# A change to a kernel

A Trainium2 kernel in raw Bass. Each change is traced through the code before it is run; then its result is given, and at the end why.

## The inputs

From the reference program:

~~~python
D_MODEL = 1024
BATCH = 1
SEQ = 256
DEPTH = 1
ATT_PATTERNS = ((128, 1), (512, 4), (2048, 16))
N_ATT_GROUPS = 3
HEADS_PER_GROUP = 4
ATT_HEADS = N_ATT_GROUPS * HEADS_PER_GROUP
HEAD_DIM = 64
ATT_WIDTH = ATT_HEADS * HEAD_DIM
ATT_OUT_WIDTH = HEADS_PER_GROUP * HEAD_DIM
REL_BUCKETS = 32
REL_MAX_DIST = 2048
RWKV_HEADS = 8
RWKV_HEAD_DIM = 64
RWKV_WIDTH = RWKV_HEADS * RWKV_HEAD_DIM
DECAY_LORA = 64
ICLR_LORA = 64
GATE_LORA = 160
RWKV_SHIFT_WIDTH = 3 * RWKV_WIDTH + DECAY_LORA + ICLR_LORA + GATE_LORA
GN_EPS = 64e-5
N_BRANCHES = 2
IN_WIDTH = 3 * ATT_WIDTH + RWKV_SHIFT_WIDTH + N_BRANCHES * D_MODEL
N_EXPERT_GROUPS = 4
EXPERTS_PER_GROUP = 8
N_EXPERTS = N_EXPERT_GROUPS * EXPERTS_PER_GROUP
TOP_K = 2
D_EXPERT = 512
ROW_BLOCK = 256
NORM_EPS = 1e-6
NEG_INF = -1e30
DEPTH_2 = 2
D_MIX = D_MODEL
N_GROUPS = 4
GROUP_WIDTH = D_MIX // N_GROUPS
N_HEADS_GROUP = GROUP_WIDTH // HEAD_DIM
CONF_KERNEL = 31
SHORT_KERNEL = 3
FFN_KERNEL = 3
D_FF = 2816
BLOCK_Q = 128
def setup_inputs(seed=0):
    out = dict(first_inputs(seed))
    for name, value in second_inputs(seed + 1).items():
        if name != "x":
            out[name + "_2"] = value
    return out
def setup_inputs(seed=0):
    import zlib
    import numpy as np
    out = dict(_drawn_inputs(seed))
    spreads = {}
    factors = {'rwkv_ln_b': 3.449, 'b_expert_router': 2.835, 'conf_dw_b_2': 2.773, 'conf_ln_b_2': 6.32}
    for name, (base, spread) in spreads.items():
        noise = np.random.default_rng([zlib.crc32(name.encode()), seed]).standard_normal(out[name].shape)
        drawn = base * np.exp(spread * noise) if base else spread * noise
        out[name] = jnp.asarray(drawn.astype(out[name].dtype))
    for name, factor in factors.items():
        out[name] = (out[name] * factor).astype(out[name].dtype)
    return out
~~~

## The kernel

This version passes the check below. Parts that the changes do not touch are left out, as marked.

~~~python
import math
from contextlib import ExitStack
import numpy as np
import concourse.bass as bass
from concourse import mybir
class Shared:
    pass
ALU = mybir.AluOpType
ACT = mybir.ActivationFunctionType
AX = mybir.AxisListType.X
F32 = mybir.dt.float32
F32R = mybir.dt.float32r
I32 = mybir.dt.int32
P = 128
SEQ = 256
TT = SEQ // P
# ... lines 17 to 21 left out
HEAD = 64
# ... lines 23 to 29 left out
SLOTS = 32
OVER = 16
SUB = 64
# ... lines 33 to 37 left out
REC_BANKS = 6
# ... lines 39 to 42 left out
def constants():
    s, t = np.arange(P)[:, None], np.arange(P)[None, :]
    same = s // SUB == t // SUB
# ... lines 46 to 50 left out
    row, col = np.arange(P)[:, None] % SUB, np.arange(SUB)[None, :]
# ... lines 52 to 57 left out
    decay = -math.exp(-0.5)
# ... lines 59 to 85 left out
    at, cols, w = {}, [], 0
    for name, a in f.items():
        at[name] = (w, a.shape[1])
        cols.append(np.asarray(a, np.float32))
        w += a.shape[1]
    return np.ascontiguousarray(np.concatenate(cols, axis=1)), at
# ... lines 92 to 96 left out
    for row in range(32):
# ... lines 98 to 121 left out
def clear_bank_semaphores(nc, m):
    ids = sorted(s.num for s in m.filled + m.drained)
    assert ids == list(range(ids[0], ids[0] + len(ids)))
    spent = sorted(s.num for s in m.spent)
    assert not spent or spent == list(range(spent[0], spent[0] + len(spent)))
    m.spent = []
    with nc.Block() as block:
        @block.gpsimd
        def _(pool):
            pool.sem_clear(range(ids[0], ids[-1] + 1))
            if spent:
                pool.sem_clear(range(spent[0], spent[-1] + 1))
# ... lines 134 to 142 left out
        self.nc, self.at = nc, at
# ... lines 144 to 171 left out
        mm = pe.matmul(m.ps[:, REC_BANKS + j, 0:SEQ], m.w_slots[g % 2][:, k, j * P:(j + 1) * P], m.hT[:, k, :],
                       start=(k == 0), stop=(k == KC - 1))
# ... lines 174 to 194 left out
def take_gates(act, m, first, last):
    for half in range(first, last):
        act.wait_ge(m.gate_done, half + 1)
        g, j = divmod(half, 2)
        act.activation(m.sig[g][:, j, :], m.ps[:, REC_BANKS + j, 0:SEQ], ACT.Sigmoid).then_inc(m.gate_taken, 1)
def piece_shape(i):
    return (2, 1024) if i == 0 else (4, 512) if i < 3 else (KC, 256)
def load_mix_piece(sp, m, a, i):
# ... lines 203 to 206 left out
    dst = m.w_slots[s][:, :, :].rearrange("p c n -> p (c n)").rearrange("p (c n) -> p c n", c=n)
    sp.dma_start(dst, src).then_inc(m.w_landed[s], 16)
# ... lines 209 to 213 left out
    uses, at = [0] * BANKS, {}
    def use(name, b):
        at[name] = (b, uses[b])
# ... lines 217 to 232 left out
    uses, at = [0] * BANKS, {}
    def use(name, b):
        at[name] = (b, uses[b])
# ... lines 236 to 253 left out
def front_part(nc, m, a):
    UNITS = PROJECT_UNITS
    SPLITS = 2
    with ExitStack() as ctx:
        def sem(n):
            return ctx.enter_context(nc.semaphore(n))
# ... lines 260 to 262 left out
        junk, sums, rstd = m.bias[:, 0:8, :], m.bias[:, KC, 0:TT], m.bias[:, KC, TT:2 * TT]
# ... lines 264 to 269 left out
        x_in, const_in, vec_in, table_in = sem("x_in"), sem("const_in"), sem("vec_in"), sem("table_in")
        const_rest = sem("const_rest")
        m.w_slots[2] = ctx.enter_context(nc.sbuf_tensor("w_slot2", [P, KC, 256], F32))
        w_slots, w_landed = m.w_slots, m.w_landed
        filled, drained = m.filled, m.drained
        rows_zero, x_squared, rstd_done, eye_done, h_done, h_hi, h_lo, split_hi, split_lo = (
            sem("rows_zero"), sem("x_squared"), sem("rstd_done"), sem("eye_done"), sem("h_done"), sem("h1_hi"),
            sem("h1_lo"), sem("w1_hi_done"), sem("w1_lo_done"))
        pads_zero, line_out, strip_out, bias_in = sem("pads_zero"), sem("line_out"), sem("strip_out"), sem("bias_in")
        a_square, a_rstd, a_normed = sem("a_square"), sem("a_rstd"), sem("a_normed")
        maxed, exped, probs_done = sem("a_maxed"), sem("a_exped"), sem("a_probs")
        quarters_taken, first_lo = sem("quarters_taken"), sem("w1_first_lo")
        m.spent = [x_in, const_in, vec_in, table_in, const_rest, rows_zero, x_squared, rstd_done, eye_done, h_done, h_hi, h_lo,
                   split_hi, split_lo, pads_zero, line_out, strip_out, bias_in, a_square, a_rstd, a_normed, maxed, exped,
                   probs_done, quarters_taken, first_lo]
# ... lines 285 to 353 left out
        def _(act):
# ... lines 355 to 386 left out
            def att_logs(u):
                b = await_filled(act, ("norm", u))
                act.activation(att_log[:, 2 * u:2 * u + 2, :], m.ps[:, b, :].rearrange("p (c t) -> p c t", c=2),
                               ACT.Ln, bias=m.c("eps"), scale=1.0 / HEAD).then_inc(drained[b], 1)
# ... lines 391 to 449 left out
        def _(pe):
            def free(name):
                b, n = FRONT_AT[name]
                if n:
                    pe.wait_ge(drained[b], n)
                return b
            def half(u, j):
                b = free(("w", u)) if j == 0 else bank(("w", u))
                for part, (w, x) in enumerate(((w_hi, x_hi), (w_hi, x_lo), (w_lo, x_hi))):
                    if j == 0:
                        pe.wait_ge(split_lo if part == 2 else split_hi, u + 1)
                    for k in range(KC):
                        cut = slice(j * P, (j + 1) * P)
                        if 6 <= u < 9:
                            lhs, rhs = x[:, k, cut], w[:, u % SPLITS, k, :]
                        else:
                            lhs, rhs = w[:, u % SPLITS, k, cut], x[:, k, :]
# ... lines 467 to 473 left out
            def first_unit():
                banks = [free(("w", 0)), free("w_first")]
                def chunk(part, k):
                    w, x = ((w_hi, x_hi), (w_lo, x_hi), (w_hi, x_lo))[part]
                    for j in range(2):
                        mm = pe.matmul(m.ps[:, banks[j], 0:SEQ], w[:, 0, k, j * P:(j + 1) * P], x[:, k, :],
                                       start=(part == 0 and k == 0), stop=(part == 2 and k == KC - 1))
                        if part == 2 and k == KC - 1:
                            mm.then_inc(filled[banks[j]], 1)
# ... lines 483 to 570 left out
            pe.transpose(m.ps[:, bank("vec"), 0:P], vec_rows[:, :], m.c("ident")).then_inc(filled[bank("vec")], 1)
# ... lines 572 to 618 left out
                ins = dve.tensor_scalar(scale_eye[:, t * P:(t + 1) * P], m.c("ident"), rstd[:, t:t + 1], None, ALU.mult)
# ... lines 620 to 738 left out
def recurrence_part(nc, m, a):
    PAIRS = 4
    with ExitStack() as ctx:
        def sem(n):
            return ctx.enter_context(nc.semaphore(n))
        sb = Room(nc, m.ring_at)
        def squares(n, k=1):
            return sb(n, [P, 16, k, SUB])
        w_upto, gate, key, o_raw = (sb(n, [P, 8, P]) for n in ("w_upto", "gate", "key", "o_raw"))
# ... lines 748 to 751 left out
        v_room, q_room, g_room, s_room = (sb(n, [P, 8, P]) for n in ("v_tok", "q_T", "g_bd", "state"))
# ... lines 753 to 759 left out
        alpha_kappa, rho_kappa = from_kappa[:, :, 0, :], from_kappa[:, :, 1, :]
        leaf, rest = low[:, :, 0, :], low[:, :, 1, :]
        beta_room, kappa_room, mu_room = sb("beta_z", [P, 16, P]), sb("kappa_z", [P, 16, P]), sb("mu_tok", [P, 16, P])
        def pair(x):
            return x.rearrange("p (c t) -> p c t", c=2)
        rate_sig = rate[:, :, :].rearrange("p (g f) n -> p g (f n)", g=2)
        m.sig = [sig_first[:, 0, :, :], sig_first[:, 1, :, :], pair(m.w_up[:, :]), pair(m.a_up[:, :]),
                 pair(m.g_up[:, 0, :]), pair(m.g_up[:, 1, :]), pair(rate_sig[:, 0, :]), pair(rate_sig[:, 1, :])]
        w_before, w_inv = mu_room[:, 0:8, :], mu_room[:, 8:16, :]
        kk, kk_sq = beta_room[:, 0:8, :], beta_room[:, 8:16, :]
        kk_inv = kappa_room[:, 0:8, :]
        sig_w = kappa_room[:, 8:16, :].rearrange("p (t f) n -> p t (f n)", t=TT)
        tanh_w = q_room[:, 0:2, :].rearrange("p a b -> p (a b)")
        sig_g = q_room[:, 2:6, :].rearrange("p (c t) n -> p c (t n)", c=2)
# ... lines 774 to 785 stand in the diff
        def applied(b):
            return m.ps[:, b, :].rearrange("p (f k d) -> p k f d", f=PAIRS, k=2)
        def rows(c0, c1):
            return m.p_rwkv[:, c0:c1, 1:SEQ + 1]
# ... lines 790 to 808 stand in the diff
        def low_unit(g):
            return beta_unit(g) + 2
        block = ctx.enter_context(nc.Block())
        @block.gpsimd
        def _(pool):
            pool.memset(tanh_w[:, :], 1.0).then_inc(ones_set, 1)
        @block.sync
        def _(sp):
            for g in range(2, WHOLE + 1):
                sp.wait_ge(m.gate_done, 2 * (g - 1))
                load_gate(sp, m, a, g)
            for q in (U_Q, U_Q + 1):
                sp.wait_ge(drained[q % REC_BANKS], q // REC_BANKS + 1)
            load_expert_chunk(sp, m, a, 1)
            b = U_STATE[2] % REC_BANKS
            sp.wait_ge(filled[b], U_STATE[2] // REC_BANKS + 1)
# ... lines 825 to 837 left out
        def _(act):
            act.preload_act_table_set("sigmoid_and_others")
            act.wait_ge(mixed, 3)
            act.wait_ge(ones_set, 1)
            act.activation(tanh_w[0:64, :], m.p_rwkv[0:64, LORA_CHUNK, 1:SEQ + 1], ACT.Tanh).then_inc(lora_act, 1)
            act.activation(sig_g[:, :, :], rows(13, 15), ACT.Sigmoid).then_inc(lora_act, 1)
# ... lines 844 to 846 left out
            for f in range(PAIRS):
# ... lines 848 to 855 left out
            for f in range(PAIRS):
                act.wait_ge(kk_raw, f + 1)
                act.activation(kk_sq[:, 2 * f:2 * f + 2, :], kk[:, 2 * f:2 * f + 2, :], ACT.Square).then_inc(kk_squared, 1)
            for f in range(PAIRS):
                q = U_CUM + f
                act.wait_ge(filled[q % REC_BANKS], q // REC_BANKS + 1)
                src = m.ps[:, q % REC_BANKS, :].rearrange("p (t k n) -> p t k n", t=TT, k=2)
                act.activation(w_upto[:, 2 * f:2 * f + 2, :], src[:, :, 0, :], ACT.Exp)
                act.activation(w_before[:, 2 * f:2 * f + 2, :], src[:, :, 1, :], ACT.Exp)
                act.activation(w_inv[:, 2 * f:2 * f + 2, :], src[:, :, 0, :], ACT.Exp, scale=-1.0
                               ).then_inc(drained[q % REC_BANKS], 1)
            act.wait_ge(clamped, 2)
            act.activation(kk_inv, kk_inv, ACT.Ln)
            act.drain()
            act.activation(kk_inv, kk_inv, ACT.Exp, scale=-0.5).then_inc(rooted, 1)
            def take(q, dst):
                act.wait_ge(filled[q % REC_BANKS], q // REC_BANKS + 1)
                act.activation(dst, m.ps[:, q % REC_BANKS, :], ACT.Copy).then_inc(drained[q % REC_BANKS], 1)
            def take_step(first, out):
                for g in range(4):
                    q = first + g
                    act.wait_ge(filled[q % REC_BANKS], q // REC_BANKS + 1)
                    act.activation(out[:, 4 * g:4 * g + 4, :], m.ps[:, q % REC_BANKS, 0:256].rearrange("p (i n) -> p i n", i=4),
                                   ACT.Copy).then_inc(drained[q % REC_BANKS], 1)
            def take_applied(first):
                for g in range(4):
                    q = first + g
                    act.wait_ge(filled[q % REC_BANKS], q // REC_BANKS + 1)
                    act.activation(mu_of(g), applied(q % REC_BANKS), ACT.Copy).then_inc(drained[q % REC_BANKS], 1)
# ... lines 885 to 900 left out
            for c, cut in enumerate(BLOCKS):
                q = U_O + c
                act.wait_ge(filled[q % REC_BANKS], q // REC_BANKS + 1)
                act.activation(o_raw[:, :, :].rearrange("p (f t) n -> p t f n", t=TT)[:, :, :, cut],
                               m.ps[:, q % REC_BANKS, :].rearrange("p (t f n) -> p t f n", t=TT, f=PAIRS), ACT.Copy
                               ).then_inc(drained[q % REC_BANKS], 1)
# ... lines 907 to 913 left out
            for j in range(2):
                q = U_VAR + j
                act.wait_ge(filled[q % REC_BANKS], q // REC_BANKS + 1)
                act.activation(o_scale[:, 4 * j:4 * j + 4, :], m.ps[:, q % REC_BANKS, :].rearrange("p (c n) -> p c n", c=4),
                               ACT.Ln, bias=m.c("gn_eps"), scale=1.0 / HEAD).then_inc(drained[q % REC_BANKS], 1)
# ... lines 919 to 928 left out
        def _(pe):
            def free(q):
                if q >= REC_BANKS:
                    pe.wait_ge(drained[q % REC_BANKS], q // REC_BANKS)
                return q % REC_BANKS
            def drained_of(q):
                pe.wait_ge(drained[q % REC_BANKS], q // REC_BANKS + 1)
            gate_tiles(pe, m, 0, 12)
            pe.wait_ge(mixed, 3)
# ... lines 938 to 943 left out
            pe.wait_ge(lora_act, 1)
# ... lines 945 to 948 left out
            pe.wait_ge(lora_act, 2)
# ... lines 950 to 964 left out
            for j in range(2):
                pe.wait_ge(kk_squared, 2 * j + 2)
# ... lines 967 to 970 left out
            pe.wait_ge(operands, 4)
            def of_heads(tt, unit, lhs, rhs, width):
                banks = [free(unit(2 * tt + par)) for par in range(2)]
                for f in range(PAIRS):
                    for cut in BLOCKS:
                        for par in range(2):
# ... lines 977 to 979 left out
                            if f == PAIRS - 1 and cut == BLOCKS[1]:
                                mm.then_inc(filled[banks[par]], 1)
# ... lines 982 to 1005 left out
            def first_step(first, lhs, rhs):
                for g in range(4):
                    b = free(first + g)
                    pe.wait_ge(start_x, g + 1)
                    for f in range(PAIRS):
                        for cut in BLOCKS:
                            mm = pe.matmul(m.ps[cut, b, f * SUB:(f + 1) * SUB], lhs[cut, 4 * g + f, :], rhs[cut, 4 * g + f, :],
                                           start=True, stop=True)
                    mm.then_inc(filled[b], 1)
            def apply(first, lhs, needs):
                for g in range(4):
# ... lines 1017 to 1019 left out
                    for f in range(PAIRS):
                        h = 2 * f + g % 2
                        for cut in BLOCKS:
                            mm = pe.matmul(m.ps[cut, b, f * P:(f + 1) * P], lhs[cut, 4 * g + f, :],
                                           mu_tok[cut, g // 2, :, h * HEAD:(h + 1) * HEAD], start=True, stop=True)
                    mm.then_inc(filled[b], 1)
            for tt in range(TT):
# ... lines 1027 to 1029 left out
                of_heads(tt, low_unit, alpha, beta_of, SUB)
# ... lines 1031 to 1039 left out
            for t in range(TT):
                drained_of(U_TOK_V + t)
                for par in range(2):
                    drained_of(U_KAPPA + 2 * t + par)
                b = free(U_BV + t)
                for h in range(8):
                    i = (2 * t + h % 2) * 4 + h // 2
                    for cut in BLOCKS:
                        mm = pe.matmul(m.ps[cut, b, h * HEAD:(h + 1) * HEAD], alpha_kappa[cut, i, :],
                                       v_tok[cut, t, h * HEAD:(h + 1) * HEAD], start=True, stop=True)
# ... lines 1050 to 1059 left out
            turn(U_TOK_B, lambda f, t: beta[:, 2 * f + t, :])
# ... lines 1061 to 1063 left out
            turn(U_TOK_K, lambda f, t: kappa[:, 2 * f + t, :])
            step(U_S11, n1, g_t, (U_S5, U_S10))
            gate_tiles(pe, m, 40, 42)
            apply(U_AF, g_t, (U_S11, U_A0))
            gate_tiles(pe, m, 42, 48)
            def of_tokens(first, parts):
                banks = [free(first + c) for c in range(2)]
                for t in range(TT):
                    for f in range(PAIRS):
                        for n, (lhs, rhs) in enumerate(parts):
                            for c, cut in enumerate(BLOCKS):
                                for par in range(2):
                                    h, i = 2 * f + par, (2 * t + par) * 4 + f
                                    at = (t * PAIRS + f) * SUB
                                    mm = pe.matmul(m.ps[par * HEAD:par * HEAD + HEAD, banks[c], at:at + SUB],
                                                   lhs[cut, t, h * HEAD:(h + 1) * HEAD], rhs[cut, i, :],
# ... lines 1080 to 1129 stand in the diff
            for j in range(2):
                pe.wait_ge(bonus_in, 4)
                b = free(U_BONUS + j)
                pe.matmul(m.ps[:, b, :], m.c("pair_ones"), bonus_raw[:, 4 * j:4 * j + 4, :], start=True, stop=True
                          ).then_inc(filled[b], 1)
# ... lines 1135 to 1141 stand in the diff
            for j in range(2):
                b = free(U_MEAN + j)
                pe.matmul(m.ps[:, b, :], m.c("pair_ones"), o_raw[:, 4 * j:4 * j + 4, :], start=True, stop=True
                          ).then_inc(filled[b], 1)
            gate_tiles(pe, m, 53, 56)
            for j in range(2):
                pe.wait_ge(o_squared, j + 1)
                b = free(U_VAR + j)
                pe.matmul(m.ps[:, b, :], m.c("pair_ones"), centred_sq[:, 4 * j:4 * j + 4, :], start=True, stop=True
                          ).then_inc(filled[b], 1)
            gate_tiles(pe, m, 56, WHOLE * GATE_TILES)
            gate_in_parts(pe, m, WHOLE)
            gate_in_parts(pe, m, WHOLE + 1)
        @block.vector
        def _(dve):
            def await_filled(q):
                dve.wait_ge(filled[q % REC_BANKS], q // REC_BANKS + 1)
                return q % REC_BANKS
            for c0, c1, dst in ((12, 15, v_room), (0, 8, beta_room), (8, 12, kappa_room)):
                d = by_chunk(dst[:, 0:2 * (c1 - c0), :])
                dve.tensor_tensor(d, m.p_rwkv[:, c0:c1, 0:SEQ], rows(c0, c1), ALU.subtract)
                dve.drain()
                for c in range(c0, c1):
                    dve.scalar_tensor_tensor(m.p_rwkv[:, c, 1:SEQ + 1], d[:, c - c0, :], m.v("rwkv_shift_mu", c),
                                             m.p_rwkv[:, c, 1:SEQ + 1], ALU.mult, ALU.add).then_inc(mixed, 1)
            dve.drain()
            for f in range(PAIRS):
                dve.tensor_scalar(by_chunk(kk)[:, f, :], m.p_rwkv[:, 4 + f, 1:SEQ + 1], m.v("rwkv_k_k", f), None,
                                  ALU.mult).then_inc(kk_raw, 1)
# ... lines 1171 to 1174 left out
            for j in range(2):
                q = U_RATE + j
                dve.wait_ge(drained[q % REC_BANKS], q // REC_BANKS + 1)
            for f in range(PAIRS):
# ... lines 1179 to 1183 left out
            for j in range(2):
# ... lines 1185 to 1187 left out
                dve.drain().then_inc(clamped, 1)
            for f in range(PAIRS):
                q = U_CUM + f
                dve.wait_ge(drained[q % REC_BANKS], q // REC_BANKS + 1)
            dve.tensor_tensor(kappa[:, :, :], key[:, :, :], w_inv, ALU.mult).then_inc(operands, 1)
            dve.tensor_tensor(alpha_rho[:, :, 1, :], m.p_rwkv[:, 0:4, 1:SEQ + 1].rearrange("p c (t n) -> p c t n", t=2),
                              w_upto[:, :, :].rearrange("p (c t) n -> p c t n", t=2), ALU.mult).then_inc(operands, 1)
            dve.tensor_tensor(rate[:, :, :], rate[:, :, :], w_inv, ALU.mult)
            dve.wait_ge(rooted, 1)
            dve.tensor_tensor(kk, kk, kk_inv, ALU.mult)
            dve.drain()
            dve.scalar_tensor_tensor(alpha_rho[:, :, 0, :], w_before, -1.0, kk, ALU.mult, ALU.mult
                                     ).then_inc(operands, 1)
            dve.tensor_tensor(beta[:, :, :], kk, rate[:, :, :], ALU.mult).then_inc(operands, 1)
            def wide(name, n=4):
                w = CONST_AT[name][1]
                return m.c(name).rearrange("p (o n) -> p o n", o=1).to_broadcast([P, n, w])
            def of(b, w=SUB):
                return m.ps[:, b, 0:4 * w].rearrange("p (i n) -> p i n", i=4)
            def masked(dst, g, b, mask):
                dve.tensor_tensor(dst[:, 4 * g:4 * g + 4, :, :].rearrange("p i k n -> p i (k n)"), of(b, P), wide(mask), ALU.mult
                                  ).then_inc(drained[b], 1)
            for g in range(4):
                i = slice(4 * g, 4 * g + 4)
                masked(from_beta, g, await_filled(beta_unit(g)), "beta_mask")
                b = await_filled(low_unit(g))
                for k, dst in enumerate((leaf, rest)):
                    mask = m.c("low_mask")[:, k * SUB:(k + 1) * SUB].rearrange("p (o n) -> p o n", o=1).to_broadcast([P, 4, SUB])
                    ins = dve.tensor_tensor(dst[:, i, :], of(b), mask, ALU.mult)
                ins.then_inc(drained[b], 1)
                dve.drain()
                dve.tensor_tensor(x_t[:, i, :], leaf_t[:, i, :], wide("square_ident"), ALU.add)
                dve.drain().then_inc(start_x, 1)
            for g in range(4):
                masked(from_kappa, g, await_filled(U_KAPPA + g), "kappa_mask")
            def add_step(first, out, other):
                for g in range(4):
                    i = slice(4 * g, 4 * g + 4)
                    b = await_filled(first + g)
                    dve.tensor_tensor(out[:, i, :], of(b), wide("square_ident") if other is None else other[:, i, :], ALU.add
                                      ).then_inc(drained[b], 1)
                dve.drain()
            def copy_step(first, out):
# ... lines 1231 to 1250 stand in the diff
                                         m.v("rwkv_r_k", f), by_chunk(key[:, :, :])[:, f, :], ALU.mult, ALU.mult
# ... lines 1252 to 1269 stand in the diff
                o = o_rows[:, :, c * SUB:(c + 1) * SUB]
# ... lines 1271 to 1278 stand in the diff
                dve.tensor_tensor(q_T[:, :, :, cut], m.ps[:, b, :].rearrange("p (t f n) -> p t f n", t=TT, f=PAIRS), rho, ALU.add
                                  ).then_inc(drained[b], 1)
            take_state(1)
            split_gate_low(dve, m, WHOLE)
            for c in range(2):
                q = U_O + c
                dve.wait_ge(drained[q % REC_BANKS], q // REC_BANKS + 1)
            add_from_state(1)
            take_state(2)
            v_bonus = by_chunk(bonus_v)
            for j in range(2):
                b = await_filled(U_BONUS + j)
                dve.tensor_tensor(v_bonus[:, 2 * j:2 * j + 2, :], m.ps[:, b, :].rearrange("p (c n) -> p c n", c=2),
                                  rows(8 + 2 * j, 10 + 2 * j), ALU.mult).then_inc(drained[b], 1)
# ... lines 1293 to 1295 left out
            for j in range(2):
                b = await_filled(U_MEAN + j)
                o = o_raw[:, 4 * j:4 * j + 4, :]
                dve.scalar_tensor_tensor(o, m.ps[:, b, :].rearrange("p (c n) -> p c n", c=4), -1.0 / HEAD, o,
# ... lines 1300 to 1307 left out
            for f in range(PAIRS):
# ... lines 1309 to 1316 left out
def mix_part(nc, m, a, ctx):
    def sem(n):
        return ctx.enter_context(nc.semaphore(n))
    SPLITS = 2
# ... lines 1321 to 1330 left out
    mixed = room("gate_mixed", [P, KC, SEQ])
    square = mixed
    filled, drained = m.filled, m.drained
    rounded = sem("mixed_rounded")
    gated, squared, folded, x_done = sem("gated"), sem("m_squared"), sem("squares_folded"), sem("x_done")
    branch_hi_done, branch_lo_done, split_hi, split_lo, router_scaled = (
        sem("branch_hi_done"), sem("branch_lo_done"), sem("w3_hi_done"), sem("w3_lo_done"), sem("router_scaled"))
    rows_taken = sem("rows_taken")
# ... lines 1339 to 1385 left out
    def mix_tensor(pe):
        terms = ((w_hi, 0), (w_hi, 1), (w_lo, 0))
        def tiles(out, i, at, x, x0, chunks, sync=None):
# ... lines 1389 to 1434 left out
        def logits(k):
            pe.wait_ge(x_done, k // 2 + 1 if k < 7 else 5)
            for t in range(TT):
                cols = slice(t * P, (t + 1) * P)
# ... lines 1439 to 1510 left out
    def mix_vector(dve):
# ... lines 1512 to 1543 left out
        dve.tensor_tensor(m.router_w, m.router_w, m.vec[:, VEC["norm2_gain"]:VEC["norm2_gain"] + KC].rearrange(
            "p (c o) -> p c o", o=1).to_broadcast([P, KC, NL]), ALU.mult).then_inc(router_scaled, 1)
# ... lines 1546 to 1569 left out
EARLY, SLOTS_R = 2, 10
EXTRA = 11
APART, TOP = 8, 9
class InRows:
    def __init__(self, rows):
        self.rows = rows
    def __getitem__(self, at):
        p, row, cols = at
        return self.rows[row][p, cols]
class InHalves:
# ... lines 1580 to 1582 left out
    def __getitem__(self, at):
        p, row, cols = at
# ... lines 1585 to 1591 left out
def load_expert_chunk(sp, m, a, g):
# ... lines 1593 to 1598 left out
    else:
        dst = expert_chunk(m, name, slot)
        for half in range(2):
            rows = slice(half * dst.rows, (half + 1) * dst.rows)
            sp.dma_start(dst.halves[half][:, :, :], src[:, rows, :]).then_inc(m.landed[slot], 16)
def moe_part(nc, m, a, out):
    NL = 4 + N_EXP
    FC = D_EXP // P
    with ExitStack() as ctx:
        def sem(n):
            return ctx.enter_context(nc.semaphore(n))
# ... lines 1610 to 1633 left out
        free = m.w_slots[1][:, :, :].rearrange("p c n -> p (c n)")
        x_quad = free[:, 0:D].rearrange("p (c n) -> p c n", c=KC)
        y_quad = free[:, D:2 * D]
        free = m.hT[:, :, :].rearrange("p c n -> p (c n)")
# ... lines 1638 to 1644 left out
        rstd_done, h_taken, x_taken, ranks_done, counts_done, starts_done = (
            sem("rstd_done2"), sem("h_taken"), sem("x_taken"), sem("ranks_done"), sem("counts_done"), sem("starts_done"))
        group_in, group_out, ratio_in, ratio_out, assigned, wide_done, booked = (
            sem("group_in"), sem("group_out"), sem("ratio_in"), sem("ratio_out"),
            sem("assigned"), sem("blocks_wide"), sem("booked"))
        picked, weighed = sem("picked"), sem("weighed")
        over_pick, over_added = sem("over_pick"), sem("over_added")
        last_rows = [sem(f"last_rows{f}") for f in range(FC)]
        OVER_SLOTS = 6
        gate_quarters_used = sem("gate_quarters_used")
        first_rows = m.first_rows
        over_landed = [sem(f"over_landed{k}") for k in range(OVER_SLOTS)]
# ... lines 1657 to 1661 left out
        filled, drained = ([sem(f"{n}{b}") for b in range(BANKS)] for n in ("moe_filled", "moe_drained"))
# ... lines 1663 to 1773 left out
        with nc.Block() as block:
# ... lines 1775 to 1778 left out
            def _(sp):
# ... lines 1780 to 1809 left out
                with sp.If(over > 0):
                    for i in range(OVER_QUADS):
                        experts = [sp.value_load(m.over_int[0:1, 4 * i + e:4 * i + e + 1], min_val=0, max_val=N_EXP - 1)
                                   for e in range(4)]
                        for k, (name, e) in enumerate(CHUNKS):
# ... lines 1815 to 1820 left out
                            dst = expert_chunk(m, name, EARLY + k % OVER_SLOTS)
# ... lines 1822 to 1826 left out
            def _(pe):
# ... lines 1828 to 1883 left out
                with pe.If(over > 0):
# ... lines 1885 to 1893 left out
                    for i in range(OVER_QUADS):
                        n = QUADS + i
                        cols = slice(4 * i * SLOTS, 4 * (i + 1) * SLOTS)
# ... lines 1897 to 1938 left out
            def _(dve):
# ... lines 1940 to 1942 left out
                def wide(x, n):
                    return x.to_broadcast([P, TT, n])
# ... lines 1945 to 2023 left out
                op(dve.tensor_copy(blocks_wide[:, :], blocks_col[:, :].to_broadcast([N_EXP, P]))).then_inc(wide_done, 1)
# ... lines 2025 to 2078 left out
OUT_ROWS = (6, 2, 4, 0)
FF = DFF // P
PIECE_OUT, PIECE_FFN = 12, 16
# ... lines 2082 to 2093 left out
    at, uses = {}, [0] * BANKS
    def use(name, b):
        at[name] = (b, uses[b])
# ... lines 2097 to 2127 left out
def load_piece(sp, m, a, l, i):
# ... lines 2129 to 2131 left out
    dst, wide = (raw.rearrange("p (c n) -> p c n", c=n) for n in (KC, 2))
# ... lines 2133 to 2135 left out
    elif i < PIECE_FFN:
        dst, c = wide, OUT_ROWS[i - PIECE_OUT]
        src = of_layer("w_out_2")[:, c:c + 2, :]
    else:
        kind, n = FFN_ORDER[i - PIECE_FFN]
        if kind == "up":
            dst = raw.rearrange("p (h c n) -> p h c n", h=2, c=KC)
            src = a["ffn_up_2"][l].rearrange("(c p) (h j n) -> p h c j n", p=P, h=2, n=P)[:, :, :, n, :]
        else:
            dst = wide
            src = of_layer("ffn_down_2")[:, 2 * n:2 * n + 2, :]
    sp.dma_start(dst, src).then_inc(m.landed2[i % RAW], 16)
# ... lines 2148 to 2167 left out
        mm = pe.transpose(m.ps[:, b, P + 2 * FF * k:P + 2 * FF * (k + 1)], m.rows2[:, k, :],
                          m.c("ident")[0:2 * FF, 0:2 * FF])
    return mm
def layers_part(nc, m, a, out, ctx):
    def sem(n):
        return ctx.enter_context(nc.semaphore(n))
# ... lines 2174 to 2213 left out
    filled, drained = ([sem(f"{n}{b}") for b in range(BANKS)] for n in ("bank_filled2_", "bank_drained2_"))
# ... lines 2215 to 2220 left out
    S = {n: sem(n) for n in total}
    pads_zero, gain_in, stored = (sem(n) for n in ("pads2_zero", "gain_in", "stored2"))
# ... lines 2223 to 2271 left out
    def load_gain(sp, l, name, tiles_normed):
        signalled(sp, l, "x_ready", tiles_normed)
        sp.dma_start(gain[:, :], a[name][l:l + 1, :].to_broadcast([P, D])).then_inc(gain_in, 16)
# ... lines 2275 to 2299 left out
    def layers_tensor(pe):
        for l in range(2):
            def free(name, k=0):
                unit = UNIT[name, k]
                if before(l, unit) > 0:
                    pe.wait_ge(drained[unit[0]], before(l, unit))
                return unit[0]
            def turn(name, first):
                banks = [free(name, n) for n in range(4)]
                for _ in range(0 if first > 0 else 3 if l > 0 else 2):
                    pe.matmul(m.ps[:, banks[0], :], m.c("ones"), m.c("iota"), start=True, stop=True)
                for t in range(TT):
# ... lines 2312 to 2316 left out
                    for c in range(KC):
                        cols = slice(c % 2 * SEQ + t * P, c % 2 * SEQ + (t + 1) * P)
                        mm = pe.matmul(m.ps[:, banks[c // 2], cols], m.x_tok[:, t, c * P:(c + 1) * P],
                                       scale_eye[:, t, :], start=True, stop=True)
                        if t == TT - 1 and c % 2:
                            mm.then_inc(filled[banks[c // 2]], 1)
# ... lines 2323 to 2329 left out
            def outputs(name, values, probs, ready):
                for c in range(2):
                    b = free(name, c)
                    for h in (2 * c, 2 * c + 1):
                        signalled(pe, l, ready, h + 1)
                        o = m.ps[(h % 2) * HEAD:(h % 2 + 1) * HEAD, b, :]
                        cols = slice(h * HEAD, (h + 1) * HEAD)
# ... lines 2337 to 2339 left out
            def entry_product(banks, i, at, h_first):
                s = half_slot(l, i)
                def chunk(part, k):
                    w, x = ((w_hi, x_hi), (w_lo, x_hi), (w_hi, x_lo))[part]
                    for j in range(2):
                        mm = pe.matmul(m.ps[:, banks[j], 0:SEQ], w[:, s, at(k, j):at(k, j) + P], x[:, k, :],
                                       start=(part == 0 and k == 0), stop=(part == 2 and k == KC - 1))
                        if part == 2 and k == KC - 1:
                            mm.then_inc(filled[banks[j]], 1)
# ... lines 2349 to 2389 left out
            def tokens_product(i, banks, x, chunk, first, last, tiles=range(TT)):
                s = half_slot(l, i)
                for t in tiles:
                    for cs in (((0,), (1,)) if last else ((0, 1),)):
# ... lines 2394 to 2402 left out
                        if last:
                            mm.then_inc(filled[banks[2 * t + cs[0]]], 1)
# ... lines 2405 to 2445 left out
            pe.matmul(m.ps[:, b, :], m.c("pair_ones"), ret_o[:, :, :], start=True, stop=True).then_inc(filled[b], 1)
# ... lines 2447 to 2449 left out
            pe.matmul(m.ps[:, b, :], m.c("pair_ones"), ret_sq[:, :, :], start=True, stop=True).then_inc(filled[b], 1)
# ... lines 2451 to 2455 left out
            banks = [free("out", n) for n in range(4)]
# ... lines 2457 to 2470 left out
            for q, (kind, n) in enumerate(FFN_ORDER):
# ... lines 2472 to 2478 left out
                if n == 0:
                    banks = [free("down", k) for k in range(4)]
# ... lines 2481 to 2484 left out
    def layers_scalar(act):
        for l in range(2):
            def copy(dst, name, func=ACT.Copy, scale=1.0):
                b = await_filled(act, l, name)
                act.activation(dst, two(m.ps[:, b, :]), func, scale=scale).then_inc(drained[b], 1)
# ... lines 2490 to 2640 left out
    def layers_vector(dve):
        for l in range(2):
# ... lines 2643 to 2647 left out
                    dve.tensor_scalar(scale_eye[:, t, :], m.c("ident"), root[:, 0, t:t + 1], None, ALU.mult
                                      ).then_inc(S["scaled"], 1)
            def post_norm(name, first, gains, tiles=range(TT), halves=False):
                dve.wait_ge(gain_in, l * 32 + 16 * gains)
                for t in tiles:
                    for c in range(2):
                        b = UNIT[name, 2 * t + c][0]
                        cols = slice(c * 512, (c + 1) * 512)
# ... lines 2656 to 2666 left out
                    for c in range(2):
                        cols = slice(c * 512, (c + 1) * 512)
# ... lines 2669 to 2874 left out
def program(nc, a, out):
    with ExitStack() as ctx:
# ... lines 2877 to 2879 left out
        m.ps = ctx.enter_context(nc.psum_tensor("ps", [P, BANKS, 512], F32))
        m.filled = [ctx.enter_context(nc.semaphore(f"bank_filled{b}")) for b in range(BANKS)]
        m.drained = [ctx.enter_context(nc.semaphore(f"bank_drained{b}")) for b in range(BANKS)]
# ... lines 2883 to 2892 left out
        m.spent = []
        m.lora_in = ctx.enter_context(nc.semaphore("lora_in"))
        with ExitStack() as one:
            m.hT = one.enter_context(nc.sbuf_tensor("hT", [P, KC, SEQ], F32))
            m.w_slots = [one.enter_context(nc.sbuf_tensor(f"w_slot{i}", [P, KC, 256], F32)) for i in range(2)] + [None]
# ... lines 2898 to 2972 left out
~~~

## The check

Each version is built for the chip and then run in the instruction-level simulator with its race detector on. The run must end, and the outputs must be finite and agree with the reference within bounds. A version can fail by a data race, a semaphore race, a deadlock, NaN or inf, wrong values, a read of memory that it has not written, or a refusal by the build. The simulator fills memory that was never written with NaN and refuses most reads of bytes that still belong to an earlier tile.

## Change 1, to the kernel above

~~~diff
--- before.py
+++ after.py
@@ -774,12 +774,12 @@
         centred_sq, o_scale = beta_room[:, 0:8, :], beta_room[:, 8:16, :]
         bonus = low[:, :, :, :].rearrange("p (h i) k n -> p h (i k n)", h=2)
         bonus_raw, bonus_v = (bonus[:, h, :].rearrange("p (c n) -> p c n", n=P) for h in range(2))
-        beta_z = beta_room[:, :, :].rearrange("p (t c f) n -> p t c (f n)", t=TT, c=2)
-        kappa_z = kappa_room[:, :, :].rearrange("p (t c f) n -> p t c (f n)", t=TT, c=2)
+        beta_tok = beta_room[:, 0:8, :].rearrange("p (t f) n -> p t (f n)", t=TT)
+        kappa_tok = kappa_room[:, 0:8, :].rearrange("p (t f) n -> p t (f n)", t=TT)
         q_T = q_room[:, :, :].rearrange("p (t f) n -> p t f n", t=TT)
         v_tok = v_room[:, :, :].rearrange("p (t f) n -> p t (f n)", t=TT)
-        g_bd = g_room[:, :, :].rearrange("p (c f) n -> p c f n", c=2)
-        state = s_room[:, :, :].rearrange("p (c f) n -> p c f n", c=2)
+        moved = g_room[:, 0:4, :].rearrange("p (c f) (r n) -> p c (f r) n", c=2, r=2)
+        state = s_room[:, 0:4, :].rearrange("p (c f) (r n) -> p c (f r) n", c=2, r=2)
         mu_tok = mu_room[:, :, :].rearrange("p (t k f) n -> p t k (f n)", t=TT, k=2)
         def mu_of(g):
             return mu_tok[:, g // 2, :, :].rearrange("p k (f r d) -> p k f r d", f=PAIRS, r=2)[:, :, :, g % 2, :]
@@ -790,19 +790,20 @@
         def by_chunk(x):
             return x.rearrange("p (c t) n -> p c (t n)", t=TT)
         filled, drained = m.filled, m.drained
+        fresh_done = sem("fresh_done")
         ones_set, mixed, lora_act, kk_raw, kk_squared = (
             sem("ones_set"), sem("mixed"), sem("lora_act"), sem("kk_raw"), sem("kk_squared"))
         clamped, rooted, operands, start_x, state_done = (
             sem("clamped"), sem("rooted"), sem("operands"), sem("start_x"), sem("state_done"))
         centred, o_squared, o_rstd, bonus_in = (
             sem("centred"), sem("o_squared"), sem("o_rstd"), sem("bonus_in"))
-        m.spent = [ones_set, mixed, lora_act, kk_raw, kk_squared, clamped, rooted, operands, start_x, state_done,
+        m.spent = [fresh_done, ones_set, mixed, lora_act, kk_raw, kk_squared, clamped, rooted, operands, start_x, state_done,
                    centred, o_squared, o_rstd, bonus_in]
         U_Z, U_RATE, U_GATE, U_CUM, U_KK = 0, 2, 4, 6, 10
         U_BETA, U_TOK_V, U_TOK_A, U_S0, U_S1, U_KAPPA, U_S2, U_S3, U_BV, U_S4 = 12, 20, 22, 24, 28, 32, 36, 40, 44, 46
         U_S5, U_S6, U_A0, U_S7, U_S8, U_TOK_B, U_S9, U_S10, U_TOK_K, U_S11 = 50, 54, 58, 62, 66, 70, 72, 76, 80, 82
-        U_AF, U_G, U_Q, U_O, U_BONUS, U_MEAN, U_VAR = 86, (90, 92), 93, 96, 100, 104, 106
-        U_STATE, U_FROM = (91, 95, 98), (None, 99, 102, 103)
+        U_AF, U_G, U_Q, U_O, U_BONUS, U_MEAN, U_VAR = 86, (90, 91), 94, 96, 100, 104, 106
+        U_STATE, U_FROM = (92, 93, 98), (None, 99, 102, 103)
         BLOCKS = (slice(0, SUB), slice(SUB, P))
         def beta_unit(g):
             return U_BETA + 4 * (g // 2) + g % 2
@@ -1080,50 +1081,59 @@
                                                    start=(n == 0), stop=(n == len(parts) - 1))
                                 if t == TT - 1 and f == PAIRS - 1 and n == len(parts) - 1:
                                     mm.then_inc(filled[banks[c]], 1)
-            def transition(c):
-                t, cb = c // 2, c % 2
-                b = free(U_G[c - 1])
+            def head_tiles(out, lhs, rhs, start, stop):
+                for par in range(2):
+                    mm = pe.matmul(out[par * HEAD:(par + 1) * HEAD, :], lhs(par), rhs(par), start=start, stop=stop)
+                return mm
+            def of_chunk(x, c, f):
+                t, cut = c // 2, BLOCKS[c % 2]
+                return lambda par: x[cut, t, (2 * f + par) * HEAD:(2 * f + par + 1) * HEAD]
+            def transitions():
+                banks = [free(U_G[c - 1]) for c in (1, 2)]
                 for f in range(PAIRS):
-                    cols = slice(f * P, (f + 1) * P)
-                    mm = pe.matmul(m.ps[:, b, cols], mu_tok[:, t, 0, cols], beta_z[:, t, cb, cols], start=True, stop=True)
-                mm.then_inc(filled[b], 1)
-            def fresh(c):
-                t, cb = c // 2, c % 2
-                b = free(U_STATE[c])
+                    for c in (1, 2):
+                        mm = head_tiles(m.ps[:, banks[c - 1], f * HEAD:(f + 1) * HEAD], of_chunk(mu_tok[:, :, 0, :], c, f),
+                                        of_chunk(beta_tok, c, f), True, True)
+                        if f == PAIRS - 1:
+                            mm.then_inc(filled[banks[c - 1]], 1)
+            def fresh(chunks):
+                banks = {c: free(U_STATE[c]) for c in chunks}
                 for f in range(PAIRS):
-                    cols = slice(f * P, (f + 1) * P)
-                    pe.matmul(m.ps[:, b, cols], beta_z[:, t, cb, cols], mu_tok[:, t, 1, cols], start=(f == 0), stop=False)
-                    mm = pe.matmul(m.ps[:, b, cols], kappa_z[:, t, cb, cols], v_tok[:, t, cols], start=False,
-                                   stop=(c == 0 and f == 3))
-                return mm
+                    for n, (lhs, rhs) in enumerate(((beta_tok, mu_tok[:, :, 1, :]), (kappa_tok, v_tok))):
+                        for c in chunks:
+                            mm = head_tiles(m.ps[:, banks[c], f * HEAD:(f + 1) * HEAD], of_chunk(lhs, c, f), of_chunk(rhs, c, f),
+                                            f == 0 and n == 0, c == 0 and f == PAIRS - 1 and n == 1)
+                            if f == PAIRS - 1 and n == 1:
+                                mm.then_inc(filled[banks[c]] if c == 0 else fresh_done, 1)
+            def of_state(x, *at):
+                return lambda par: x[(slice(par * HEAD, (par + 1) * HEAD),) + at]
             def carried(c):
                 drained_of(U_G[c - 1])
                 b = U_STATE[c] % REC_BANKS
+                pe.wait_ge(state_done, c)
+                pe.wait_ge(fresh_done, c)
                 for f in range(PAIRS):
-                    pe.wait_ge(state_done, 4 * (c - 1) + f + 1)
-                    mm = pe.matmul(m.ps[:, b, f * P:(f + 1) * P], g_bd[:, c - 1, f, :], state[:, (c - 1) % 2, f, :],
-                                   start=False, stop=(f == 3))
+                    mm = head_tiles(m.ps[:, b, f * HEAD:(f + 1) * HEAD], of_state(moved, c - 1, f, slice(0, HEAD)),
+                                    of_state(state, (c - 1) % 2, f, slice(0, HEAD)), False, f == PAIRS - 1)
                 mm.then_inc(filled[b], 1)
             def from_state(c):
                 t, cb = c // 2, c % 2
                 b = free(U_FROM[c])
                 for f in range(PAIRS):
-                    mm = pe.matmul(m.ps[:, b, f * SUB:(f + 1) * SUB], state[:, (c - 1) % 2, f, :],
-                                   q_T[:, t, f, cb * SUB:(cb + 1) * SUB], start=True, stop=True)
+                    mm = head_tiles(m.ps[:, b, f * SUB:(f + 1) * SUB], of_state(state, (c - 1) % 2, f, slice(0, HEAD)),
+                                    of_state(q_T, t, f, BLOCKS[cb]), True, True)
                 mm.then_inc(filled[b], 1)
             for t in range(TT):
                 drained_of(U_TOK_B + t)
                 drained_of(U_TOK_K + t)
             for g in range(4):
                 drained_of(U_AF + g)
-            transition(1)
-            fresh(0).then_inc(filled[U_STATE[0] % REC_BANKS], 1)
-            transition(2)
+            transitions()
+            fresh((0, 1))
             of_tokens(U_Q, ((mu_tok[:, :, 0, :], rho_beta),))
-            fresh(1)
             carried(1)
             of_tokens(U_O, ((mu_tok[:, :, 1, :], rho_beta), (v_tok, rho_kappa)))
-            fresh(2)
+            fresh((2,))
             for c in range(2):
                 drained_of(U_Q + c)
             from_state(1)
@@ -1135,7 +1145,7 @@
             carried(2)
             from_state(2)
             gate_tiles(pe, m, 48, 51)
-            pe.wait_ge(state_done, 12)
+            pe.wait_ge(state_done, 3)
             from_state(3)
             gate_tiles(pe, m, 51, 53)
             drained_of(U_FROM[3])
@@ -1231,20 +1241,18 @@
                 for g in range(4):
                     b = await_filled(first + g)
                     dve.tensor_copy(out[:, 4 * g:4 * g + 4, :], of(b)).then_inc(drained[b], 1)
-            def spread(first, dst):
+            def copy_turned(first, dst):
                 for t in range(TT):
                     b = await_filled(first + t)
-                    dve.tensor_scalar(dst[:, t, 0, :], m.ps[:, b, :], m.c("half_rows")[:, 0:1], None, ALU.mult)
-                    dve.tensor_scalar(dst[:, t, 1, :], m.ps[:, b, :], m.c("half_rows")[:, 1:2], None, ALU.mult
-                                      ).then_inc(drained[b], 1)
+                    dve.tensor_copy(dst[:, t, :], m.ps[:, b, :]).then_inc(drained[b], 1)
             add_step(U_S3, x_t, x_t)
             add_step(U_S4, x_t, x_t)
             copy_step(U_S6, n1_t)
             copy_step(U_S8, n2_t)
-            spread(U_TOK_B, beta_z)
+            copy_turned(U_TOK_B, beta_tok)
             add_step(U_S9, g_t, None)
             add_step(U_S10, g_t, g_t)
-            spread(U_TOK_K, kappa_z)
+            copy_turned(U_TOK_K, kappa_tok)
             add_step(U_S11, g_t, g_t)
             for f in range(PAIRS):
                 dve.scalar_tensor_tensor(by_chunk(bonus_raw)[:, f, :], m.p_rwkv[:, f, 1:SEQ + 1],
@@ -1252,18 +1260,14 @@
                                          ).then_inc(bonus_in, 1)
             def take_transition(c):
                 b = await_filled(U_G[c - 1])
-                g = g_bd[:, c - 1, :, :]
-                dve.tensor_tensor(g, of(b, P), wide("pair_ones"), ALU.mult)
-                dve.drain()
-                dve.tensor_tensor(g, g, wide("ident"), ALU.add).then_inc(drained[b], 1)
+                dve.tensor_tensor(moved[:, c - 1, :, :], of(b), wide("square_ident"), ALU.add).then_inc(drained[b], 1)
             def take_state(c):
                 t, end = c // 2, (c % 2) * SUB + SUB - 1
                 b = await_filled(U_STATE[c])
-                for f in range(PAIRS):
-                    dve.scalar_tensor_tensor(
-                        state[:, c % 2, f, :], m.ps[:, b, f * P:(f + 1) * P], w_upto[:, 2 * f + t, end:end + 1],
-                        m.c("pair_ones"), ALU.mult, ALU.mult).then_inc(state_done, 1)
-                dve.drain().then_inc(drained[b], 1)
+                decay = w_upto[:, :, end:end + 1].rearrange("p (f t) o -> p f t o", t=TT)[:, :, t, :]
+                dve.tensor_tensor(state[:, c % 2, :, :], of(b), decay.to_broadcast([P, PAIRS, HEAD]), ALU.mult
+                                  ).then_inc(drained[b], 1)
+                dve.drain().then_inc(state_done, 1)
             o_rows = by_chunk(o_raw)
             def add_from_state(c):
                 b = await_filled(U_FROM[c])
@@ -1271,8 +1275,8 @@
                 dve.tensor_tensor(o, m.ps[:, b, 0:256].rearrange("p (f n) -> p f n", f=PAIRS), o, ALU.add
                                   ).then_inc(drained[b], 1)
             take_transition(1)
+            take_transition(2)
             take_state(0)
-            take_transition(2)
             for c, cut in enumerate(BLOCKS):
                 b = await_filled(U_Q + c)
                 rho = alpha_rho[:, :, 1, :].rearrange("p (f t) n -> p t f n", t=TT)[:, :, :, cut]
~~~

### Trace

1. The diff, hunk by hunk.
- Views: `beta_z`/`kappa_z` become `beta_tok`/`kappa_tok` on rows 0:8 of their rooms, shape [P, 2, 512]. `moved` and `state` become [P, 2, 4, 64] on rows 0:4.
- New semaphore `fresh_done`, added to `m.spent`. Units: U_G (90,91), U_STATE (92,93,98), U_Q 94.
- PE: `transitions`, `fresh`, `carried` and `from_state` issue 64×64 tiles through `head_tiles`.
- PE order: `fresh((0, 1))` moves before `of_tokens(U_Q)`; the `state_done` wait 12 becomes 3.
- DVE: `spread` becomes `copy_turned`; `take_transition` is one add; `take_state` is one multiply with one `state_done` increment.
- DVE order: both transitions come before `take_state(0)`.

2. Contiguity of `spent`. `fresh_done` is allocated directly before `ones_set` and is in the list. The old list started at `ones_set` and was contiguous, so consecutive numbering keeps the assert true.

3. Units, as bank = q%6 and use = q//6. 90→(0,15), 91→(1,15), 92→(2,15), 93→(3,15), 94→(4,15), 95→(5,15). 96→(0,16), 97→(1,16), 98→(2,16), 99→(3,16), 100→(4,16), 101→(5,16), 102→(0,17), 103→(1,17). Each of 90..103 is used once. Increments of `filled`: 90 and 91 in `transitions`, 92 in `fresh` (c == 0), 93 and 98 in `carried`. Increments of `drained`: one each in `take_transition` and `take_state`. The counts stay one per unit.

4. Deadlock? PE `transitions` needs the drains of 84 and 85 (S11), which precede it on DVE. `fresh((0, 1))` needs the drains of 86 and 87, already awaited by `drained_of(U_AF + g)`. `of_tokens(94)` needs 88 and 89, likewise. `carried(1)` needs the drain of 90, `state_done` ≥ 1 and `fresh_done` ≥ 1. DVE runs `take_transition(1)`, `(2)` and `take_state(0)` on units filled earlier, so these arrive. `of_tokens(96)` needs the drains of 90 and 91. `fresh((2,))` frees 98 by the drain of 92. `from_state(1)` frees 99 by the drain of 93 from `take_state(1)`, which follows only the Q takes. BONUS 100 and 101 need the Q drains. `carried(2)` needs `state_done` 2 and `fresh_done` 2. `from_state(2)` frees 102 by the ACT drain of 96. SP waits on `drained[4]`, `drained[5]` ≥ 16 and `filled[2]` ≥ 17, all reached. No cycle forms.

5. Semaphore values. `fresh_done` rises once for c=1 and once for c=2. `fresh((2,))` is issued after `carried(1)`, so value 1 has a single source. `state_done` counts 1, 2, 3 on `dve.drain()`, in DVE order; `carried(c)` waits for c, and `from_state(3)` for 3. Every wait names one increment.

6. Row tiles sharing a bank. The Trainium skill, "PSUM — Partial Sum Buffer", states that different row tiles cannot access one bank at the same time, and that the collision it measured is per bank × quadrant.
- `transitions`: c=1 has `cut` 64:128 into bank 0, c=2 has `cut` 0:64 into bank 1; `par` changes only the output partitions and the head's columns. One row tile per bank.
- `fresh((0, 1))`: c=0 uses rows 0:64 into bank 2, c=1 rows 64:128 into bank 3.
- `carried(1)` writes bank 3 partitions 0:64 from rows 0:64, where `fresh` wrote from rows 64:128. `pe.wait_ge(fresh_done, c)` waits on the last matmul of that chunk, and that page says matmuls complete in program order. That orders the pair, and the same holds for c=2 in bank 2.
- Inside `carried` and `from_state`, par 0 (rows 0:64) writes partitions 0:64 and par 1 (rows 64:128) writes partitions 64:128 of one bank with no wait between. The quadrants are disjoint (0-1 against 2-3). The printed passing `first_step` writes `m.ps[cut, b, ...]` from `lhs[cut, ...]` in this same diagonal form. By the bank × quadrant granularity there is no collision.
- Bank reuse: `from_state(1)` in bank 3 follows the drain of 93, and `fresh((2,))` in bank 2 follows the drain of 92.

7. Written-bits. In `fresh`, start is true for both `par` at f=0, n=0 only. Each clears its own two quadrants of the bank. At f=1..3, n=0 finds clear bits and overwrites; n=1 adds. `carried` adds with start false. Could another start clear bank 3 in between? `of_tokens(U_Q)` uses banks 4 and 5. For bank 2, between `fresh((2,))` and `carried(2)` come banks 3, 4 and 5 only in the printed lines. The sums survive. `transitions` and `from_state` use start on every matmul and never accumulate.

8. Values. Old transition: `mu_tok[t,0]`ᵀ times `beta_z`, with tokens outside the half zeroed, masked to diagonal head blocks, plus identity. New: for c=1, t=0, tokens 64:128, head 2f+par columns; the output at partitions par·64, columns f·64, is the same diagonal block. `of(b)` reads columns 0:256 as [4, 64], all written on all 128 partitions. `square_ident` is already broadcast against [P, 4, 64] in `add_step`; its definition is left out, and its use there is as an identity per 64-row block. `moved[:, c-1]` is [(f r)=4, 64], matching index f.
`fresh`: the last trip c=2 has t=1, tokens 0:64, `beta_tok`ᵀ·`mu` plus `kappa_tok`ᵀ·`v_tok`, the old operand order. `take_state`: `w_upto` row index 2f+t equals `(f t)` with t=2; c=1 gives end 127, c=2 gives t=1, end 63. `from_state`: `state[par rows]`ᵀ·`q_T[par rows, t, f, cut]` is what the block-diagonal product gave. The results agree.

9. SBUF writers and readers. `beta_tok` and `kappa_tok` are written by `copy_turned`, with `drained` incremented on the copy; PE waits `drained_of(U_TOK_B + t)` and `(U_TOK_K + t)`. Rows 0:8 were overwritten at the same point before, so earlier readers of `kk` and `kk_inv` are ordered as they were. `moved` is read after `drained_of(U_G[c - 1])`. `state` slot 0 is rewritten by `take_state(2)`; its readers `carried(1)` and `from_state(1)` precede `carried(2)`, whose `filled` DVE awaits. `from_state(1)` and `(2)` sit behind the `state_done` waits in `carried`. `q_T` is covered by `drained_of(U_Q + c)`.

10. Removed drain and neighbours. The drain in `take_transition` served only its own read of `g`. The stale-read warning in the Trainium skill, "VectorE: DVE Perf Modes", concerns same-engine read-after-write; `take_state` reads PSUM and the ACT-written `w_upto`, awaited at the U_CUM drains. The writes to `g_room` and `s_room` cover a subset of the old bytes.

11. Legality. Each new DVE op has one PSUM input and one SBUF input. Matmul operands start at partition 0 or 64 on both sides; `of_tokens` already has the off-diagonal form. No space is added beyond one semaphore.

12. Weighing. No fault was followed to a failure. The riskiest new access is `carried(c)` accumulating from another row tile into the bank `fresh` wrote, closed by `pe.wait_ge(fresh_done, c)`. The residual risk is the detector treating the diagonal tiles as a bank conflict. The forecast is a pass.

Verdict before the run: it passes the check (chance of passing: 85 in 100).

### Result

The version passed the check. It also gave the right result on a Trainium2 chip.

## Why change 1 passed

A near version failed with a data race:

~~~text
PsumBankConflict: PSUM bank conflict (core 0): PE WRITE(ps) and the earlier PE WRITE(ps) both use PSUM bank 3, partitions 0-31, and nothing orders them: the earlier instruction is PE instruction #1628 and engine PE is only synchronized with PE instructions through #1627. PSUM collision: two Tensor Engine matmuls from different row tiles (stationary operands at SBUF partitions 64 and 0, tiling mode 64x64) write the same PSUM bank quadrant (partitions 0-63 and 0-63) without ordering. The PE array runs different row tiles of one tiling mode concurrently; on trn2 this is NRT error 1004 (PSUM_COLLISION) at 4 or more fp32 columns per matmul and silently wrong sums at 1-2 columns.
[cut]
~~~

From that version to this one:

~~~diff
--- before.py
+++ after.py
@@ -791,4 +791,5 @@
             return x.rearrange("p (c t) n -> p c (t n)", t=TT)
         filled, drained = m.filled, m.drained
+        fresh_done = sem("fresh_done")
         ones_set, mixed, lora_act, kk_raw, kk_squared = (
             sem("ones_set"), sem("mixed"), sem("lora_act"), sem("kk_raw"), sem("kk_squared"))
@@ -797,5 +798,5 @@
         centred, o_squared, o_rstd, bonus_in = (
             sem("centred"), sem("o_squared"), sem("o_rstd"), sem("bonus_in"))
-        m.spent = [ones_set, mixed, lora_act, kk_raw, kk_squared, clamped, rooted, operands, start_x, state_done,
+        m.spent = [fresh_done, ones_set, mixed, lora_act, kk_raw, kk_squared, clamped, rooted, operands, start_x, state_done,
                    centred, o_squared, o_rstd, bonus_in]
         U_Z, U_RATE, U_GATE, U_CUM, U_KK = 0, 2, 4, 6, 10
@@ -1103,6 +1104,6 @@
                             mm = head_tiles(m.ps[:, banks[c], f * HEAD:(f + 1) * HEAD], of_chunk(lhs, c, f), of_chunk(rhs, c, f),
                                             f == 0 and n == 0, c == 0 and f == PAIRS - 1 and n == 1)
-                            if c == 0 and f == PAIRS - 1 and n == 1:
-                                mm.then_inc(filled[banks[c]], 1)
+                            if f == PAIRS - 1 and n == 1:
+                                mm.then_inc(filled[banks[c]] if c == 0 else fresh_done, 1)
             def of_state(x, *at):
                 return lambda par: x[(slice(par * HEAD, (par + 1) * HEAD),) + at]
@@ -1111,4 +1112,5 @@
                 b = U_STATE[c] % REC_BANKS
                 pe.wait_ge(state_done, c)
+                pe.wait_ge(fresh_done, c)
                 for f in range(PAIRS):
                     mm = head_tiles(m.ps[:, b, f * HEAD:(f + 1) * HEAD], of_state(moved, c - 1, f, slice(0, HEAD)),
~~~

`fresh((0, 1))` and `carried(1)` build one sum in bank 3 (`U_STATE[1]` = 93, 93 % 6 = 3) from different row tiles. For c=1, `of_chunk` reads SBUF partitions 64:128 and par 0 writes PSUM partitions 0:64. In `carried(1)`, par 0 writes those same partitions from operands at 0:64. The old matmuls took full 128-partition operands, so only one row tile was involved.

The rule is in the message: different row tiles of one tiling mode must not write one bank quadrant unordered. The Trainium skill, "PSUM — Partial Sum Buffer", reports that collision as measured. It also quotes a wider vendor wording, for the whole bank, which the unsynchronised diagonal pairs in `head_tiles` do not meet. Those pairs passed the check and gave the right result on the chip.

`pe.wait_ge(fresh_done, c)` keeps it right. It waits on the chunk's last matmul, and that page says matmuls complete in program order.

The near version lacked both the increment and the wait, and its message names bank 3 with stationary partitions 64 and 0. Likely #1627 is chunk 0's last matmul, known through `filled`, `take_state(0)` and `state_done`, and #1628 is the next one, chunk 1's par 0. Chunk 2 has the mirrored pair in bank 2 (98 % 6), partitions 64:128; without the wait that case is not run.

The trace in hindsight. One sentence of step 11 is false, without effect on the verdict: the new `dve.tensor_copy(dst[:, t, :], m.ps[:, b, :])` in `copy_turned` has one PSUM input and no SBUF input. Step 6 decided it: it named the pair of `fresh` at rows 64:128 and `carried(1)` at rows 0:64 in bank 3, and the wait that orders them. The unit table of step 3 and the waits of step 4 recount correctly.

The pass settles the doubt of step 12: the detector accepts the diagonal tiles on disjoint quadrants, and the chip run gave the right result with them.

Step 2 assumed consecutive semaphore numbers. Step 8 inferred `square_ident` from its use, its definition being left out. Step 10 rested, for `g_room` and `s_room`, on the writes covering a subset of the old bytes. The result bears out all three.

To carry over. When full 128-partition matmuls are split into 64×64 tiles, list for every PSUM bank quadrant the start partition of each writer's operands. Where that partition changes, find a semaphore wait tied to the earlier matmul's completion or an explicit drain.
